# A change to a kernel

A Trainium2 kernel in Tile. Each change is traced through the code before it is run; then its result is given, and at the end why.

## The inputs

From the reference program:

~~~python
D_MODEL = 2048
BATCH = 1
SEQ = 256
DEPTH = 1
ATTN_WIDTH = D_MODEL // 2
ATTN_HEAD_DIM = 128
N_ATTN_HEADS = ATTN_WIDTH // ATTN_HEAD_DIM
SSM_WIDTH = D_MODEL - ATTN_WIDTH
SSM_HEAD_DIM = 64
N_SSM_HEADS = SSM_WIDTH // SSM_HEAD_DIM
N_SSM_GROUPS = 2
SSM_HEADS_PER_GROUP = N_SSM_HEADS // N_SSM_GROUPS
D_STATE = 128
SSM_CONV = 4
SSM_CHUNK = 256
SSM_CONV_CH = SSM_WIDTH + 2 * N_SSM_GROUPS * D_STATE
MOBA_BLOCK = 256
MOBA_TOPK = 3
MOBA_Q_CHUNK = 32
REL_BUCKETS = 32
REL_MAX_DIST = 128
FFN_DIM = 5632
FFN_CONV = 3
IN_COLS = 3 * ATTN_WIDTH + 2 * SSM_WIDTH + 2 * N_SSM_GROUPS * D_STATE + N_SSM_HEADS
EPS = 1e-6
GRID_W = 64
MEM_LEN = 256
NA_HEADS = 8
NA_HEAD_DIM = 128
NA_WIDTH = NA_HEADS * NA_HEAD_DIM
NA_ROWS_MAX = 8
NA_COLS = 16
MLA_HEADS = 8
MLA_Q_RANK = 512
MLA_KV_RANK = 256
MLA_NOPE_DIM = 128
MLA_ROPE_DIM = 64
MLA_V_DIM = 128
MLA_QK_DIM = MLA_NOPE_DIM + MLA_ROPE_DIM
MLA_WIDTH = MLA_HEADS * MLA_V_DIM
ROPE_THETA = 10000.0
Q_BLOCK = 128
X_HEADS = 4
def setup_inputs(seed=0):
    out = dict(first_inputs(seed))
    for name, value in second_inputs(seed + 1).items():
        if name != "x":
            out[name + "_2"] = value
    return out
def setup_inputs(seed=0):
    import zlib
    import numpy as np
    out = dict(_drawn_inputs(seed))
    spreads = {}
    factors = {'norm_mix_g': 2.761,
     'conv_ssm_b': 8.0,
     'd_skip': 4.111,
     'ssm_norm_g': 3.47,
     'norm_ffn_g': 3.278,
     'conv_ffn_b': 8.0,
     'ln_mix_2': 2.926,
     'q_norm_2': 8.0,
     'kv_norm_2': 4.916,
     'na_out_norm_2': 5.122,
     'mla_out_norm_2': 5.479,
     'ln_mem_2': 8.0,
     'mem_norm_2': 8.0,
     'ln_ffn_2': 5.037,
     'final_norm_2': 2.789}
    for name, (base, spread) in spreads.items():
        noise = np.random.default_rng([zlib.crc32(name.encode()), seed]).standard_normal(out[name].shape)
        drawn = base * np.exp(spread * noise) if base else spread * noise
        out[name] = __import__('jax').numpy.asarray(drawn.astype(out[name].dtype))
    for name, factor in factors.items():
        out[name] = (out[name] * factor).astype(out[name].dtype)
    return out
~~~

## The kernel

This version passes the check below. Parts that the changes do not touch are left out, as marked.

~~~python
from collections import defaultdict
from contextlib import ExitStack
import numpy as np
import concourse.bass as bass
import concourse.bacc as bacc
import concourse.tile as tile
from concourse import mybir
from concourse.bass_utils import run_bass_kernel_spmd
import concourse._compat as _compat
def _warn_once_fixed(msg, *args, **kwargs):
    kwargs.pop("level", None)
_compat.warn_once_per_call_stack = _warn_once_fixed
_compat.log.warn_once_per_call_stack = _warn_once_fixed
try:
    bass.log.warn_once_per_call_stack = _warn_once_fixed
except Exception:
    pass
F = mybir.dt.float32
R = mybir.dt.float32r
AF = mybir.ActivationFunctionType
OP = mybir.AluOpType
AX = mybir.AxisListType
PSUM = bass.MemoryType.PSUM
DRAM = bass.MemoryType.DRAM
T = 256
DM = 2048
KT = 16
NF = 44
FC = 22
EPS = 1e-6
NEG = -1e30
VECS = [
    ("mem_norm_2", 16), ("c", 16), ("norm_mix_g", 16), ("attn_norm_g", 8), ("conv_ssm_w", 48), ("conv_ssm_b", 12), ("ssm_norm_g", 8),
    ("norm_ffn_g", 16), ("conv_ffn_w", 264), ("conv_ffn_b", 88), ("final_norm_g", 16), ("ln_mix_2", 16),
    ("q_norm_2", 4), ("kv_norm_2", 2), ("na_out_norm_2", 8), ("mla_out_norm_2", 8), ("ln_mem_2", 16),
    ("ln_ffn_2", 16), ("final_norm_2", 16), ("b_ada", 96), ("d_skip", 8),
]
VOFF = {}
# ... lines 39 to 42 left out
NVEC = _o
KO_FT = [44, 40, 41, 42, 43] + list(range(24, 32))
IN1_KO = [(ft, kt) for kt in range(KT) for ft in KO_FT]
KH = KT // 2
SQ_TILES = [(ft, kt) for ft in range(16) for kt in range(KT)]
XK_TILES = [(ft, kt) for ks in (range(KH), range(KH, KT)) for ft in range(4) for kt in ks] + SQ_TILES[64:]
IN1_Z = [[(ft, kt) for ft in range(32, 40) for kt in ks] for ks in (range(KH), range(KH, KT))]
IN1_V = [[(half, kt) for half in range(2) for kt in ks] for ks in (range(KH), range(KH, KT))]
IN1_QK = [(ft, kt) for h in range(8) for ft in (h, 8 + h) for kt in range(KT)]
V_TILES = [(half, kt) for half in range(2) for kt in range(KT)]
X_TILES = [(half, kt) for half in range(4) for kt in range(KT)]
def out_tiles(lead, late, n_lead):
    t = [(ft, "b", kt) for ft in range(n_lead) for kt in lead]
    t += [(ft, "a", kt) for ft in range(n_lead) for kt in late]
    for ft in range(n_lead, 16):
        t += [(ft, "b", kt) for kt in lead] + [(ft, "a", kt) for kt in late]
    return t
OUT_TILES = out_tiles(range(8, 16), range(8), 4)
UP_TILES = [(ft, kt) for f in range(NF) for ft in (f, NF + f) for kt in range(KT)]
UP_KO = [(ft, kt) for kt in range(KT) for f in range(4) for ft in (f, NF + f)]
UP1_TILES = UP_KO + UP_TILES[len(UP_KO):]
DN_TILES = [(c, ft, kt) for c in range(NF // FC) for ft in range(16) for kt in range(c * FC, (c + 1) * FC)]
IN2_KV = [(ft, kt) for ft in (28, 29) for kt in range(KT)]
IN2_KR = [(30, kt) for kt in range(KT)]
IN2_CQ = [(ft, kt) for ft in range(24, 28) for kt in range(KT)]
IN2_QK = [(ft, kt) for h in range(8) for ft in (h, 8 + h) for kt in range(KT)]
UKV_V = [(0, 0), (0, 1), (1, 0), (1, 1)]
XO_TILES = ([(ft, kt) for ft in range(3) for kt in range(12)] + [(ft, kt) for ft in range(3) for kt in range(12, 16)]
            + [(ft, kt) for ft in range(3, 16) for kt in range(KT)])
def mla_tiles(p):
    t = [(("k", 2 * p + e), kt) for e in range(2) for kt in range(2)]
    t += [(("q", 2 * p + e), kt) for e in range(2) for kt in range(4)]
    t += [(("r", p), kt) for kt in range(4)]
    return t
class Unit:
    def __init__(self, src, width, steps):
        self.src, self.width, self.steps = src, width, steps
class Kern:
    LH = 3
    HB = 4
    RB = 5
    NPG = 39
    NHP = 10
    AR = 0.66
    PE1 = 2
    PY = 6
    PE2 = 1
    PX = 0
    GF = 14
    PE0 = 0
    CS = 2
    DTD = 8
    XD = 9
    SG = 3
    SO = 9
    CBD = 6
    ND = 3
    AX = 53
    AE = 6
    def __init__(self, ctx, tc, d, out):
        self.tc, self.nc, self.d, self.out = tc, tc.nc, d, out
        e = ctx.enter_context
        self.cst = e(tc.tile_pool(name="cst", bufs=1))
        self.rawp = e(tc.tile_pool(name="rawp", bufs=self.RB))
        self.hip = e(tc.tile_pool(name="hip", bufs=self.HB))
        self.lop = e(tc.tile_pool(name="lop", bufs=self.HB))
        self.pgp = e(tc.tile_pool(name="pgp", bufs=self.NPG))
        self.hpp = e(tc.tile_pool(name="hpp", bufs=self.NHP))
        self.kpp = e(tc.tile_pool(name="kpp", bufs=7))
        self.stp = e(tc.tile_pool(name="stp", bufs=8))
        self.drp = e(tc.tile_pool(name="drp", bufs=1, space=DRAM))
        self.mmp = e(tc.tile_pool(name="mmp", bufs=4, space=PSUM))
        self.sp = e(tc.tile_pool(name="sp", bufs=2, space=PSUM))
        self.ptp = e(tc.tile_pool(name="ptp", bufs=1, space=PSUM))
        self.op = e(tc.tile_pool(name="op", bufs=1, space=PSUM))
        e(tc.manual_schedule())
        self.now = 0
        self.due = defaultdict(list)
        self.rc, self.rb = {}, {}
        self.nsub, self.pool_every = 0, self.PE0
    def pg(self, name, shape=(128, 512), dt=F):
        return self.pgp.tile(list(shape), dt, name=name, tag="pg")
    def hp(self, name, shape=(128, 256), dt=F):
        return self.hpp.tile(list(shape), dt, name=name, tag="hp")
    def keep(self, name):
        return self.kpp.tile([128, T], F, name=name, tag="kp")
    def st(self, name, n=4):
        return self.stp.tile([128, 8], F, name=name, tag="st")[:, :n]
    def ps(self, pool, name):
        return {"mm": self.mmp, "S": self.sp, "PT": self.ptp, "O": self.op}[pool].tile([128, 512], F, name=name, tag=pool)
    def vec(self, name, i=0, n=1):
        o, _ = VOFF[name]
        return self.vecs[:, o + i:o + i + n]
    def later(self, delay, fn, *a):
        self.due[self.now + max(1, delay)].append((fn, a))
    def slot(self):
        self.now += 1
        for fn, a in self.due.pop(self.now, []):
            fn(*a)
    def flush(self):
        while self.due:
            self.slot()
    def run(self, stream, between):
# ... lines 146 to 148 left out
        for i, u in enumerate(stream):
            if isinstance(u, Unit):
                n = (len(wait) + 1) // 2
                order += wait[:n] + [(i, 0)] + wait[n:] + [(i, 1)]
                wait = []
# ... lines 154 to 158 left out
        def loads():
            while st["dma"] < len(stream) and st["live"] < self.RB:
                u = stream[st["dma"]]
                if not (isinstance(u, tuple) and u[0] == "do"):
                    r = self.rawp.tile([128, DM], F, name="raw", tag="raw")
                    src = u.src if isinstance(u, Unit) else self.d["w_ada"][u[1]]
                    if st["dma"]:
                        nc.sync.dma_start(r, src)
                    else:
                        for p, (a, b) in enumerate(((0, 512), (512, 1024), (1024, DM))):
                            nc.sync.dma_start(r[:, a:b], src[:, a:b])
                            if p == 0:
                                between()
# ... lines 172 to 176 left out
        def split_next():
# ... lines 178 to 180 left out
            if isinstance(u, Unit):
                r = raws[i][:, h * 1024:(h + 1) * 1024]
                hi = self.hip.tile([128, 1024], R, name="whi", tag="whi")
                lo = self.lop.tile([128, 1024], R, name="wlo", tag="wlo")
                self.nsub += 1
                eng = nc.gpsimd if self.pool_every and self.nsub % self.pool_every == 0 else nc.vector
                for a, b in (((0, 512), (512, 1024)) if self.nsub == 1 else ((0, 1024),)):
                    nc.scalar.activation(hi[:, a:b], r[:, a:b], AF.Copy)
                    eng.tensor_tensor(lo[:, a:b], r[:, a:b], hi[:, a:b].bitcast(F), op=OP.subtract)
                parts[i, h] = (hi, lo)
                if h == 1:
                    del raws[i]
                    st["live"] -= 1
            elif u[0] == "ada":
# ... lines 195 to 199 left out
                if h == 1:
                    del raws[i]
                    st["live"] -= 1
                    nc.vector.scalar_tensor_tensor(self.mod[:, j:j + 1], self.adot[:, 2 * j:2 * j + 1],
                                                   self.adot[:, 2 * j + 1:2 * j + 2], self.vec("b_ada", j),
                                                   op0=OP.add, op1=OP.add)
                    if u[2] is not None:
                        u[2]()
# ... lines 208 to 229 left out
    def _spans(self, keys):
        first, last = {}, {}
        for i, k in enumerate(keys):
            first.setdefault(k, i)
            last[k] = i
        return first, last
    def lin_b(self, src, tiles, act, evac, place=None, pair=False, pool=lambda b: "mm"):
        nc = self.nc
        keys = [t[:-1] for t in tiles]
        first, last = self._spans(keys)
        place = place or (lambda key: (key, 0))
        banks = {}
        def step(i):
            key, kt = keys[i], tiles[i][-1]
            def go(hi, lo):
                b, o = place(key)
                start = i == first[key] and (not pair or b not in banks)
                if b not in banks:
                    banks[b] = self.ps(pool(b), "acc")
                p = banks[b][:, o:o + T]
                a = act(kt)
                nc.tensor.matmul(p, hi, a[:, 0], start=start, stop=False, skip_group_check=pair)
                nc.tensor.matmul(p, hi, a[:, 1], start=False, stop=False, skip_group_check=pair)
                nc.tensor.matmul(p, lo, a[:, 0], start=False, stop=(i == last[key]), skip_group_check=pair)
                if i == last[key]:
                    if evac(key if len(key) > 1 else key[0], banks[b]) != "keep":
                        del banks[b]
            return go
        n = len(tiles) // 16
        assert len(tiles) == 16 * n
        return [Unit(src[u], 128, [step(u * 16 + j) for j in range(16)]) for u in range(n)]
# ... lines 261 to 267 left out
            def go(hi, lo):
                if i == first[key]:
                    accs[key] = [self.ps("mm", "acc") for _ in range(2)]
                a = act(kt)
                for tb in range(2):
                    p = accs[key][tb]
                    c = slice(tb * 128, (tb + 1) * 128)
                    nc.tensor.matmul(p, a[:, 0, c], hi, start=(i == first[key]), stop=False)
                    nc.tensor.matmul(p, a[:, 0, c], lo, start=False, stop=False)
                    nc.tensor.matmul(p, a[:, 1, c], hi, start=False, stop=(i == last[key]))
                    if i == last[key]:
                        evac(key, tb, p)
# ... lines 280 to 282 left out
    def mk_act(self, src, g=None, name="act"):
        nc = self.nc
        a = self.pg(name, (128, 2, T), R)
        if g is None:
            nc.scalar.activation(a[:, 0], src, AF.Copy)
            nc.vector.tensor_tensor(a[:, 1], src, a[:, 0].bitcast(F), op=OP.subtract)
        else:
            nc.scalar.activation(a[:, 0], src, AF.Copy, scale=g)
            nc.vector.scalar_tensor_tensor(a[:, 1], src, g, a[:, 0].bitcast(F), op0=OP.mult, op1=OP.subtract)
        return a
    def sq_add(self, sums, src, g=None, fresh=False, to=0, eng=None):
        nc = self.nc
        fresh = fresh or not sums
        t = self.hp("sq")
        if g is None:
            nc.scalar.activation(t, src, AF.Square)
        else:
            nc.scalar.activation(t, src, AF.Square, scale=g)
        if fresh:
            sums.append(t)
        else:
            (eng or nc.gpsimd).tensor_tensor(sums[to], sums[to], t, op=OP.add)
    def ms_cols(self, accs):
        nc = self.nc
        p = self.ps("S", "ssum")
        for i, sums in enumerate(accs):
            for tb in range(2):
                for j, t in enumerate(sums):
                    nc.tensor.matmul(p[:, 2 * i + tb:2 * i + tb + 1], t[:, tb * 128:(tb + 1) * 128], self.ones[:, 0:1],
                                     start=(j == 0), stop=(j == len(sums) - 1))
        return p
    def power(self, out, src):
        self.nc.gpsimd.tensor_tensor(out, src, self.mhalf, op=OP.pow)
    def spread(self, c, name, pool=None):
        nc = self.nc
        p = self.ps("S", "rsb")
        for tb in range(2):
            nc.tensor.matmul(p[:, tb * 128:(tb + 1) * 128], c[:, tb:tb + 1].to_broadcast([128, 128]), self.ident,
                             start=True, stop=True)
        o = pool or self.hp(name)
        nc.scalar.activation(o, p[:, :T], AF.Copy)
        return o
    def norm(self, key, acc, width, wait=2, keep=False, then=None):
        nc = self.nc
        p = self.ms_cols([acc])
        c = self.cst.tile([128, 2], F, name="rc_" + key)
        nc.scalar.activation(c, p[:, :2], AF.Identity, scale=1.0 / width, bias=self.eps)
        self.power(c, c)
        self.rc[key] = c
        def second():
            self.rb[key] = self.spread(c, "rb_" + key, self.keep("rb_" + key) if keep else None)
            if then:
                then()
        if wait:
            self.later(wait, second)
        else:
            second()
# ... lines 340 to 354 left out
    def p_t(self, P):
        nc = self.nc
        p = self.ps("PT", "pt")
        for kb in range(2):
            for qb in range(2):
                nc.tensor.transpose(p[:, kb * T + qb * 128:kb * T + qb * 128 + 128],
                                    P[:, qb * T + kb * 128:qb * T + kb * 128 + 128], self.ident)
        o = self.pg("ptS")
        nc.scalar.activation(o, p, AF.Copy)
        return o
    def build(self):
        nc, d = self.nc, self.d
        cst = self.cst
        self.consts = cst.tile([128, 960], F, name="consts")
        self.vecs = cst.tile([128, NVEC], F, name="vecs")
        self.mhalf = cst.tile([128, 2], F, name="mhalf")
        self.eps = cst.tile([128, 1], F, name="eps")
        self.x = cst.tile([128, KT, T], F, name="x")
        self.sc = cst.tile([128, DM], F, name="sc")
        self.adot = cst.tile([128, 192], F, name="adot")
        self.mod = cst.tile([128, 96], F, name="mod")
        self.ag = cst.tile([128, 32], F, name="ag")
        self.dtb = cst.tile([16, 1], F, name="dtb")
        self.al = cst.tile([128, 16], F, name="al")
        self.gg = cst.tile([128, 16], F, name="gg")
# ... lines 380 to 398 left out
        def load_mem(i):
            nc.sync.dma_start(memt[i], d["memT"][:, 2 * i:2 * i + 2])
        load_mem(0)
        load_mem(1)
        c = self.vec("c", 0, KT)
        nc.scalar.activation(c, c, AF.Silu)
        cb = [self.ps(pool, "cb") for pool in ("S", "S", "O", "PT")]
        for j in range(KT):
            nc.tensor.matmul(cb[j // 4][:, j % 4 * 128:j % 4 * 128 + 128], self.vec("c", j).to_broadcast([128, 128]),
                             self.ident, start=True, stop=True)
        def spread_c():
            for i in range(4):
                nc.scalar.activation(self.sc[:, i * 512:(i + 1) * 512], cb[i], AF.Copy)
        self.later(1, spread_c)
        macts = [None] * KT
        msum = []
        def mem_acts(k0):
            for kt in range(k0, k0 + 8):
                macts[kt] = self.mk_act(memt[kt // 2][:, kt % 2], self.vec("mem_norm_2", kt))
        def mem_squares(q):
            for kt in range(4 * q, 4 * q + 4):
                self.sq_add(msum, memt[kt // 2][:, kt % 2], fresh=kt < 2, to=kt % 2, eng=(nc.gpsimd, nc.vector)[kt % 2])
            if q == 3:
                self.later(4, lambda: self.norm("mem", msum, DM, wait=2, keep=True))
        def load_consts():
            nc.sync.dma_start(self.consts[:, 128:], d["consts"][:, 128:])
            nc.sync.dma_start(self.dtb, d["dt_bias"])
            nc.sync.dma_start(self.al, bass.AP(tensor=d["a_log"].tensor, offset=d["a_log"].offset, ap=[[0, 128], [1, 16]]))
            nc.sync.dma_start(self.vecs[:, 32:], d["vecs"][:, 32:])
            self.rel_load()
            self.later(30, self.rel_bias)
# ... lines 430 to 432 left out
        def load_x(i):
            nc.sync.dma_start(self.x[:, 4 * i:4 * i + 4], d["xT"][:, 4 * i:4 * i + 4])
        def square_x(q):
            for ft in range(4 * q, 4 * q + 4):
                self.sq_add(xs, self.x[:, ft])
            if q == 3:
                self.later(8, lambda: self.norm("x", xs, DM, wait=2, keep=True))
        def ada_done(ft):
            self.ada_ab(ft, 0, "norm_mix_g")
            self.later(2 if self.now > 50 else 52 + ft - self.now, self.ada_norm, ft, 0, x_acts, "x")
        ada = []
        for ft in range(16):
# ... lines 445 to 447 left out
        for ft in range(16):
            pairs.append([("ada", 48 + ft, None), ("ada", 64 + ft, lambda ft=ft: self.ada_ab(ft, 1, "norm_ffn_g"))])
        ada += sum(pairs[:16 - self.ND], [])
        last = [("ada", j, None) for j in range(80, 96)]
        mix = self.mixer1()
        head = self.mem_units(macts) + mix
        n = len(ada)
        stream = []
        def pace(i):
            a = self.AR * (min(i, self.AX) - 2)
            return a if i <= self.AX else a + (n - a) * (i - self.AX) / (len(head) - self.AE - self.AX)
        for i, u in enumerate(head):
            need = 0 if i < 32 else 2 * KH if i < 40 else min(32, 2 * ((16 * (i - 40) + 15) // 13 + 1))
            while ada and n - len(ada) < max(need, pace(i)):
                stream.append(ada.pop(0))
            stream.append(u)
            if i == 1:
                stream += [("do", lambda i=i: load_mem(i), True) for i in range(4, 8)] + [("do", lambda: mem_acts(8), False)]
            if i in (1, 2, 3):
                stream += [("do", lambda q=q: mem_squares(q), False) for q in ((0,), (1, 2), (3,))[i - 1]]
            if i == 3:
                stream.append(("do", load_consts, True))
            if 4 <= i < 8:
                stream.append(("do", lambda q=i - 4: load_x(q), True))
            if 6 <= i < 10:
                stream.append(("do", lambda q=i - 6: square_x(q), False))
            for at, every in ((50, 1), (53 + self.PY, self.PE1)):
                if i == at:
                    stream.append(("do", lambda e=every: setattr(self, "pool_every", e), False))
        assert not ada
        stream.append(("do", lambda: setattr(self, "pool_every", self.PE2), False))
        ffn = self.ffn1()
        late = sum(pairs[16 - self.ND:], [])
        for i, u in enumerate(ffn):
            if i == 8 + self.PX:
                stream.append(("do", lambda: setattr(self, "pool_every", 0), False))
            while late and i >= 8 - len(late) * 8 / (2 * self.ND):
                stream.append(late.pop(0))
            stream.append(u)
            if last and i >= self.GF and i % 2 == 1:
                stream.append(last.pop(0))
        stream += self.mixer2()
        stream += self.xattn()
        stream += self.ffn2()
        def between():
            load_mem(2)
            load_mem(3)
            mem_acts(0)
        self.run(stream, between)
        self.flush()
    def ada_ab(self, ft, which, g):
        nc = self.nc
        o = 48 * which + ft
        a = self.ag[:, 16 * which + ft:16 * which + ft + 1]
        nc.vector.scalar_tensor_tensor(a, self.mod[:, o + 16:o + 17], 1.0, self.vec(g, ft), op0=OP.add, op1=OP.mult)
    def ada_norm(self, ft, which, acts, norm):
        nc = self.nc
        rs = self.rb[norm]
        o = 48 * which + ft
        t = self.hp("nx")
        shift = self.mod[:, o:o + 1]
        nc.vector.scalar_tensor_tensor(t, self.x[:, ft], self.ag[:, 16 * which + ft:16 * which + ft + 1], rs,
                                       op0=OP.mult, op1=OP.mult)
        a = self.pg("act", (128, 2, T), R)
        nc.scalar.activation(a[:, 0], t, AF.Identity, bias=shift)
        nc.vector.scalar_tensor_tensor(a[:, 1], t, shift, a[:, 0].bitcast(F), op0=OP.add, op1=OP.subtract)
        acts[ft] = a
    def mem_units(self, macts):
        nc, d = self.nc, self.d
        self.kx = self.drp.tile([16, 128, T], F, name="kx")
        self.vx = self.drp.tile([4, 128, 2, 512], F, name="vx")
        kxs = {}
        def ev_k(ft, p):
            self.later(max(3, 20 - self.now), store_k, ft, p)
        def store_k(ft, p):
            if ft % 2 == 0:
                kxs[ft // 2] = self.pg("kxs", (128, 2, T))
            t = kxs[ft // 2]
            nc.vector.tensor_tensor(t[:, ft % 2], p[:, :T], self.rb["mem"], op=OP.mult)
            if ft % 2:
                nc.gpsimd.dma_start(self.kx[ft - 1:ft + 1].rearrange("f p t -> p f t"), t)
        def ev_v(half, tb, p):
            t = self.pg("vxs")
            nc.scalar.activation(t, p, AF.Copy, scale=self.rc["mem"][:, tb:tb + 1])
            nc.gpsimd.dma_start(self.vx[half, :, tb], t)
        act = lambda kt: macts[kt]
        return self.lin_b(d["w_xk"], XK_TILES, act, ev_k, pool=lambda b: {4: "O", 5: "PT"}.get(b[0], "mm")) + self.lin_a(d["w_xv"], X_TILES, act, ev_v)
    def rel_load(self):
        nc, d = self.nc, self.d
        self.relb = self.cst.tile([33, 8], F, name="rb")
        self.oh = self.pg("oh")
        nc.vector.memset(self.relb, NEG)
        nc.sync.dma_start(self.relb[0:32], d["rel_bias"])
        nc.sync.dma_start(self.oh[:33, :384], d["onehot"])
    def rel_bias(self):
        nc = self.nc
        p = self.ps("S", "relp")
        nc.tensor.matmul(p[:8, :384], self.relb, self.oh[:33, :384], start=True, stop=True)
        t = self.pg("relv")
        nc.scalar.activation(t[:8, :384], p[:8, :384], AF.Copy)
        self.rv = self.drp.tile([8, 384], F, name="rv")
        nc.gpsimd.dma_start(self.rv, t[:8, :384])
    def mixer1(self):
        nc, d = self.nc, self.d
        act = lambda kt: self.xa[kt]
        W = d["w_in"]
        xc, xbc, z = {}, {}, {}
        dt = {}
        def conv(i, p, t):
            w = lambda j: self.vec("conv_ssm_w", 12 * j + i)
            nc.scalar.activation(t, p[:, :T], AF.Identity, scale=w(3), bias=self.vec("conv_ssm_b", i))
            for s in range(1, 4):
                nc.vector.scalar_tensor_tensor(t[:, s:], p[:, :T - s], w(3 - s), t[:, s:], op0=OP.mult, op1=OP.add)
            self.later(2, lambda: nc.scalar.activation(t, t, AF.Silu))
        def half_page(store, key, j, name):
            if j % 2 == 0:
                store[key, j // 2] = self.pg(name, (128, 2, T))
            return store[key, j // 2][:, j % 2]
        ko = {}
        def ev_ko(ft, bank):
            if ft == 44:
                return ev_dt(ft, bank)
            if ft % 2 == 0:
                return "keep"
            ko[ft] = self.pg("ko")
            nc.scalar.activation(ko[ft], bank, AF.Copy)
            for f in (ft - 1, ft):
                self.later(2 + self.CS * (KO_FT.index(f) - 1), conv_ko, f, ko[ft][:, (f % 2) * T:(f % 2) * T + T])
        def conv_ko(f, src):
            if f < 40:
                conv(f - 24, src, half_page(xc, "x", f - 24, "xc"))
            elif f < 42:
                conv(f - 32, src, half_page(xbc, "b", f - 40, "xb"))
            else:
                conv(f - 32, src, half_page(xbc, "c", f - 42, "xcc"))
            if f == 43:
                self.later(self.CBD, cb, 0)
                self.later(self.CBD + 2, cb, 1)
        CB, X, G = {}, {}, {}
        def cb(g):
            b, c = xbc["b", 0][:, g], xbc["c", 0][:, g]
            p = self.ps("S", "cb")
            nc.tensor.matmul(p[:, :T], b[:, 0:128], c, start=True, stop=True)
            nc.tensor.matmul(p[:, T:384], b[:, 128:256], c[:, 128:256], start=True, stop=True)
            CB[g] = self.pg("cbm")
            nc.vector.tensor_tensor(CB[g][:, :T], p[:, :T], self.U, op=OP.mult)
            nc.vector.tensor_tensor(CB[g][:, T:384], p[:, T:384], self.tri, op=OP.mult)
        def ev_dt(ft, p):
            t = self.hp("dtT")
            nc.scalar.activation(t[:16], p[:16, :T], AF.Identity, bias=self.dtb)
            self.later(self.DTD, dt_nat, t)
        def dt_nat(t):
# ... lines 600 to 605 left out
            A = self.cst.tile([128, 32], F, name="A")
            D = self.cst.tile([128, 32], F, name="dtn")
# ... lines 608 to 631 left out
        def x_nat(ft):
            p = self.ps("PT", "xT")
            for tb in range(2):
                nc.tensor.transpose(p[:, tb * 128:(tb + 1) * 128], xc["x", ft // 2][:, ft % 2, tb * 128:(tb + 1) * 128],
                                    self.ident)
            o = half_page(X, "X", ft, "xn").rearrange("p (b h e) -> p b h e", b=2, h=2)
            pv = p[:, :T].rearrange("p (b h e) -> p b h e", b=2, h=2)
            for tb in range(2):
                nc.vector.tensor_tensor(o[:, tb], pv[:, tb], dt["D"][:, tb, 2 * ft:2 * ft + 2, None].to_broadcast([128, 2, 64]),
                                        op=OP.mult)
        def ev_z0(ft, p):
            nc.scalar.activation(half_page(z, "z", ft - 32, "zs"), p[:, :T], AF.Copy)
        def ev_z(ft, p):
            t = z["z", (ft - 32) // 2][:, ft % 2]
            nc.vector.tensor_tensor(t, p[:, :T], t, op=OP.add)
            if ft == 39:
                self.later(2, silu_z)
        ready = []
        def silu_z():
            for i in range(4):
                nc.scalar.activation(z["z", i], z["z", i], AF.Silu)
            for i, ft in enumerate(ready):
                self.later(2 + 2 * i, gate_y, ft)
            ready.append(None)
            self.later(16, load_bias, 0)
        def seg_m(h):
            G["M", h] = M = self.hp("segM", (128, 2, 128))
            for tb in range(2):
                nc.scalar.activation(M[:, tb], self.strict, AF.Copy, scale=dt["A"][:, tb, h:h + 1])
        def seg(h):
            A, M = dt["A"], G.pop(("M", h))
            p = self.ps("S", "seg")
            nc.tensor.matmul(p[:, :T], M[:, 0], self.U, start=True, stop=False)
            nc.tensor.matmul(p[:, 128:T], A[:, 1, h:h + 1].to_broadcast([128, 128]), self.tri, start=False, stop=True)
            nc.tensor.matmul(p[:, T:384], M[:, 1], self.tri, start=True, stop=True)
            G[h] = self.pg("G")
            g = G[h][:, :384]
            nc.scalar.activation(g, p[:, :384], AF.Exp)
            nc.gpsimd.tensor_tensor(g, g, CB[h // 8][:, :384], op=OP.mult)
# ... lines 671 to 685 left out
        def gate_y(ft):
            zt = z["z", ft // 2][:, ft % 2]
            nc.gpsimd.tensor_tensor(zt, zt, xc["x", ft // 2][:, ft % 2], op=OP.mult)
            gi = ft // 4
            self.sq_add(gsum.setdefault(gi, []), zt, fresh=ft % 4 == 3)
            if ft % 4 == 3:
                self.later(6, group_norm, gi)
        def group_norm(gi):
            self.norm("ssm%d" % gi, gsum[gi], 512, wait=3, then=lambda: group_acts(gi))
        def group_acts(gi):
            rs = self.rb["ssm%d" % gi]
            for i in range(4):
                ft = 4 * gi + i
                zt = z["z", ft // 2][:, ft % 2]
                nc.gpsimd.tensor_tensor(zt, zt, rs, op=OP.mult)
                self.later(2 + 2 * i, ssm_act, ft, zt)
        def ssm_act(ft, zt):
            sacts[8 + ft] = self.mk_act(zt, self.vec("ssm_norm_g", ft))
        V, q = {}, {}
        def ev_v0(half, tb, p):
            V[tb, half] = self.pg("v")
            nc.scalar.activation(V[tb, half], p, AF.Copy)
        def ev_v(half, tb, p):
            nc.vector.tensor_tensor(V[tb, half], p, V[tb, half], op=OP.add)
        def ev_qk(ft, p):
            t = self.hp("qk")
            nc.scalar.activation(t, p[:, :T], AF.Copy, scale=128 ** -0.5 if ft < 8 else 1.0)
            q[ft] = t
            if ft < 7:
                load_bias(ft + 1)
            if ft >= 8:
                self.later(2, scores, ft - 8)
        def load_bias(h):
            q["b", h] = b = self.hp("relb")
            rv = self.rv
            nc.gpsimd.dma_start(b, bass.AP(tensor=rv.tensor, offset=rv.offset + h * 384, ap=[[1, 128], [1, T]]))
        def scores(h):
            qt, kt_, b = q.pop(h), q.pop(8 + h), q.pop(("b", h))
            p = self.ps("S", "s")
            nc.tensor.matmul(p[:, 0:128], self.J, b[:, 128:256], start=True, stop=False)
            nc.tensor.matmul(p[:, 0:128], qt[:, 0:128], kt_[:, 0:128], start=False, stop=True)
            nc.tensor.matmul(p[:, 128:384], self.J, b, start=True, stop=False)
            nc.tensor.matmul(p[:, 128:384], qt[:, 128:256], kt_, start=False, stop=True)
            P = self.pg("P")
            self.soft(p, P, [(0, 128), (128, 384)])
            self.later(4 if h == 7 else 6, trans, h, P)
        def trans(h, P):
            p = self.ps("PT", "pt")
            for i in range(3):
                nc.tensor.transpose(p[:, i * 128:(i + 1) * 128], P[:, i * 128:(i + 1) * 128], self.ident)
            o = self.pg("ptS")
            nc.scalar.activation(o[:, :384], p[:, :384], AF.Copy)
            self.later(2 if h == 7 else 3, pv, h, o)
        asum = []
        def pv(h, o):
            p = self.ps("O", "o")
            c = slice((h % 4) * 128, (h % 4) * 128 + 128)
            nc.tensor.matmul(p[:, :T], V[0, h // 4][:, c], o[:, :T], start=True, stop=False)
            nc.tensor.matmul(p[:, 128:T], V[1, h // 4][:, c], o[:, T:384], start=False, stop=True)
            self.sq_add(asum, p[:, :T], fresh=h == 7)
            sacts[h] = self.mk_act(p[:, :T], self.vec("attn_norm_g", h))
            if h == 7:
                self.later(1, lambda: self.norm("attn", asum, 1024, wait=1, keep=True))
# ... lines 749 to 780 left out
        def ev_up(ft, p):
            t = self.hp("up")
            w = lambda j: self.vec("conv_ffn_w", 88 * j + ft)
            nc.scalar.activation(t, p[:, :T], AF.Identity, scale=w(2), bias=self.vec("conv_ffn_b", ft))
            for s in (1, 2):
                nc.vector.scalar_tensor_tensor(t[:, s:], p[:, :T - s], w(2 - s), t[:, s:], op0=OP.mult, op1=OP.add)
            self.later(2, gate, ft, t)
        def gate(ft, t):
            if ft < NF:
                nc.scalar.activation(t, t, AF.Silu)
                tmp[ft] = t
            else:
                nc.vector.tensor_tensor(t, t, tmp.pop(ft - NF), op=OP.mult)
                self.later(1, product, ft - NF, t)
        def product(f, t):
            gt[f] = self.mk_act(t)
        def ev_ko(ft, bank):
            if ft < NF:
                return "keep"
            t = self.pg("ko")
            nc.scalar.activation(t, bank, AF.Copy)
            f = ft - NF
            self.later(2 + 3 * f, ev_up, f, t[:, :T])
            self.later(3 + 3 * f, ev_up, ft, t[:, T:])
        self.s12 = ([], [])
        self.xa3 = {}
        def ev_dn(key, p):
            c, ft = key
            x = self.x[:, ft]
            nc.vector.scalar_tensor_tensor(x, p[:, :T], self.mod[:, 80 + ft:81 + ft], x, op0=OP.mult, op1=OP.add)
            if c == NF // FC - 1:
                if ft == 0:
                    nc.vector.tensor_tensor(self.gg, self.vec("final_norm_g", 0, 16), self.vec("ln_mix_2", 0, 16), op=OP.mult)
                self.later(1 if ft == 15 else 2, squares, ft, x)
        def squares(ft, x):
            self.sq_add(self.s12[0], x, fresh=ft == 15)
            self.sq_add(self.s12[1], x, self.vec("final_norm_g", ft), fresh=ft == 15)
            self.xa3[ft] = self.mk_act(x, self.gg[:, ft:ft + 1])
            if ft == 15:
                self.later(2, self.two_norms)
# ... lines 821 to 828 left out
    def two_norms(self):
        nc = self.nc
        p = self.ms_cols([self.s12[0], self.s12[1]])
        c = self.cst.tile([128, 8], F, name="rc_two")
# ... lines 833 to 835 left out
        nc.vector.tensor_tensor(c[:, 2:4], c[:, 2:4], c[:, 0:2], op=OP.mult)
        nc.vector.tensor_scalar(c[:, 2:4], c[:, 2:4], EPS, None, op0=OP.add)
        self.power(c[:, 2:4], c[:, 2:4])
        nc.vector.tensor_tensor(c[:, 4:6], c[:, 2:4], c[:, 0:2], op=OP.mult)
        self.rs12c = c[:, 4:6]
        def second():
            self.rs12 = self.spread(c[:, 4:6], "", self.keep("rs12"))
            self.rsf = self.spread(c[:, 0:2], "", self.keep("rsf"))
        self.later(1, second)
    def mixer2(self):
        nc, d = self.nc, self.d
        W = d["w_in_2"]
# ... lines 848 to 851 left out
        def ev_kv(ft, p):
            i = ft - 28
            t = self.hp("ckv")
            nc.vector.tensor_tensor(t, p[:, :T], self.rs12, op=OP.mult)
            kva[i] = self.mk_act(t, self.vec("kv_norm_2", i))
            self.sq_add(sums["kv"], t, fresh=True)
            if i == 1:
                self.later(3, kv_norm)
        def kv_norm():
            self.norm("kv", sums["kv"], 256, keep=True)
            for ft in range(KT):
                self.later(8 + ft, x_b, ft)
        def x_b(ft):
            x = self.x[:, ft]
            nc.vector.scalar_tensor_tensor(x, x, self.vec("final_norm_g", ft), self.rsf, op0=OP.mult, op1=OP.mult)
        def rope(src, dst):
            p = self.ps("O", "sw")
            nc.tensor.matmul(p[:, :T], self.perm, src, start=True, stop=True)
            t = self.hp("sw")
            nc.vector.tensor_tensor(t, p[:, :T], st["sin"], op=OP.mult)
            nc.vector.tensor_tensor(dst, src, st["cos"], op=OP.mult)
            nc.vector.tensor_tensor(dst, dst, t, op=OP.add)
        def ev_kr(ft, p):
            cs = self.pg("cossin", (128, 2, T))
            nc.gpsimd.dma_start(cs, d["cossin"])
            st["cos"], st["sin"] = cs[:, 0], cs[:, 1]
            t = self.hp("kr0")
            nc.vector.tensor_tensor(t, p[:, :T], self.rs12, op=OP.mult)
            st["kr"] = self.keep("kr")
            self.later(2, rope, t, st["kr"])
        def ev_cq(ft, p):
            i = ft - 24
            t = self.hp("cq")
            nc.vector.tensor_tensor(t, p[:, :T], self.rs12, op=OP.mult)
            cqa[i] = self.mk_act(t, self.vec("q_norm_2", i))
            self.sq_add(sums["cq"], t, fresh=i == 3)
            if i == 3:
                self.later(3, lambda: self.norm("q", sums["cq"], 512, keep=True))
        V, Vm, q = {}, {}, {}
        oacts = {}
        def ev_v(half, tb, p):
            V[tb, half] = self.pg("vna")
            nc.scalar.activation(V[tb, half], p, AF.Copy, scale=self.rs12c[:, tb:tb + 1])
        def ev_vm(half, tb, p):
            if half == 1 and tb == 0:
                load_bias(0)
            Vm[tb, half] = self.pg("vmla")
            nc.scalar.activation(Vm[tb, half], p, AF.Copy, scale=self.rc["kv"][:, tb:tb + 1])
        def trans(h, P, V_, kt, g, who):
            o = self.p_t(P)
            self.later(2, pv, h, o, V_, kt, g, who)
        def pv(h, o, V_, kt, g, who):
            p = self.ps("O", "o")
            c = slice((h % 4) * 128, (h % 4) * 128 + 128)
            nc.tensor.matmul(p[:, :T], V_[0, h // 4][:, c], o[:, :T], start=True, stop=False)
            nc.tensor.matmul(p[:, :T], V_[1, h // 4][:, c], o[:, T:], start=False, stop=True)
            st["n", who] = st.get(("n", who), 0) + 1
            self.sq_add(sums[who], p[:, :T], fresh=st["n", who] == 8)
            oacts[kt] = self.mk_act(p[:, :T], self.vec(g, h))
            if st["n", who] == 8:
                self.later(1, out_norm, who)
        def out_norm(who):
            self.norm(who, sums[who], 1024, wait=1, keep=True)
        def ev_pair(key, p):
            what, h = key
            t = self.hp("mla" + what)
            nc.vector.tensor_tensor(t, p[:, :T], self.rb["kv" if what == "k" else "q"], op=OP.mult)
            q["m" + what, h] = t
            if what == "r":
                self.later(1, rope, t, t2 := self.hp("qr"))
                q["qr", h] = t2
                for e in range(2):
                    self.later(4 + 3 * e, mla_scores, 2 * h + e)
        def mla_scores(h):
            k_, q_, qr = q.pop(("mk", h)), q.pop(("mq", h)), q["qr", h // 2]
            q.pop(("mr", h // 2), None)
            e = h % 2
            s = slice(64 * e, 64 * e + 64)
            p = self.ps("S", "s")
            for qb in range(2):
                c = slice(qb * 128, qb * 128 + 128)
                o = p[:, qb * T:(qb + 1) * T]
                nc.tensor.matmul(o, q_[:, c], k_, start=True, stop=False)
                nc.tensor.matmul(o, qr[s, c], st["kr"][s, :], start=False, stop=True)
            P = self.pg("P")
            self.soft(p, P, [(0, T), (T, 2 * T)], sc=192 ** -0.5)
            self.later(4, trans, h, P, Vm, 8 + h, "mla_out_norm_2", "mlas")
        def ev_qk(ft, p):
            t = self.hp("qk")
            if ft < 8:
                nc.vector.scalar_tensor_tensor(t, p[:, :T], 128 ** -0.5, self.rs12, op0=OP.mult, op1=OP.mult)
            else:
                nc.vector.tensor_tensor(t, p[:, :T], self.rs12, op=OP.mult)
            q["n", ft] = t
            if ft < 7:
                load_bias(ft + 1)
            if ft >= 8:
                self.later(2, na_scores, ft - 8)
        def load_bias(h):
            q["nb", h] = b = self.pg("nab", (128, 2, 4, 64))
            rp = d["rpb"]
            for r in range(4):
                nc.gpsimd.dma_start(b[64 * (r % 2):64 * (r % 2) + 64, r // 2],
                                    bass.AP(tensor=rp.tensor, offset=rp.offset + (h * 15 + 7 - r) * 127,
                                            ap=[[1, 64], [127, 4], [1, 64]]))
            self.later(4, mask_bias, b)
        def mask_bias(b):
            bv = b.rearrange("p a b c -> p (a b) c")
            nc.gpsimd.tensor_tensor(bv, bv, self.namask[:, None, :].to_broadcast([128, 8, 64]), op=OP.add)
        def na_scores(h):
            q_, k_, b = q.pop(("n", h)), q.pop(("n", 8 + h)), q.pop(("nb", h))
            p = self.ps("S", "s")
            for qb in range(2):
                o = p[:, qb * T:(qb + 1) * T]
                nc.tensor.matmul(o, self.J2, b[:, qb].rearrange("p b c -> p (b c)"), start=True, stop=False)
                nc.tensor.matmul(o, q_[:, qb * 128:qb * 128 + 128], k_, start=False, stop=True)
            P = self.pg("P")
            self.soft(p, P, [(0, T), (T, 2 * T)])
            self.later(4, trans, h, P, V, h, "na_out_norm_2", "nas")
# ... lines 971 to 985 left out
        def ev_out(key, bank):
            ft, grp = key
            if grp == "b":
                return "keep"
            x = self.x[:, ft]
            t, u = self.hp("mixt"), self.hp("mixu")
            nc.vector.tensor_tensor(t, bank[:, 0:T], self.rb["mlas"], op=OP.mult)
            nc.vector.tensor_tensor(u, bank[:, T:], self.rb["nas"], op=OP.mult)
            nc.vector.tensor_tensor(t, t, u, op=OP.add)
            nc.vector.tensor_tensor(x, x, t, op=OP.add)
            self.next_act(ft, self.s3, self.xa4, "ln_mem_2")
        units += self.lin_b(d["w_out_2"], OUT_TILES, lambda kt: oacts[kt], ev_out,
                            place=lambda key: (key[0], 0 if key[1] == "b" else T))
        return units
    def next_act(self, ft, s, acts, g):
        x = self.x[:, ft]
        last = ft == 15
        def go():
            self.sq_add(s, x, fresh=last)
            acts[ft] = self.mk_act(x, self.vec(g, ft))
        if last:
            go()
            self.later(2, lambda: self.norm(g, s, DM, wait=1, keep=True))
        else:
            self.later(2, go)
    def xattn(self):
        nc, d = self.nc, self.d
        q, kv, oacts = {}, {}, {}
        def ev_q(ft, p):
            h, j = divmod(ft, 4)
            if j % 2 == 0:
                q[h, j // 2] = self.pg("xq", (128, 2, T))
            nc.vector.tensor_tensor(q[h, j // 2][:, j % 2], p[:, :T], self.rb["ln_mem_2"], op=OP.mult)
            if j == 0:
                load(h)
            if j == 3:
                self.later(2, scores, h)
        def load(h):
            for i in range(2):
                kv["k", h, i] = self.pg("kxl", (128, 2, T))
                nc.gpsimd.dma_start(kv["k", h, i], self.kx[4 * h + 2 * i:4 * h + 2 * i + 2].rearrange("f p t -> p f t"))
            for tb in range(2):
                kv["v", h, tb] = self.pg("vxl")
                nc.gpsimd.dma_start(kv["v", h, tb], self.vx[h, :, tb])
        def scores(h):
            p = self.ps("S", "s")
            for qb in range(2):
                for j in range(4):
                    nc.tensor.matmul(p[:, qb * T:(qb + 1) * T], q[h, j // 2][:, j % 2, qb * 128:qb * 128 + 128],
                                     kv["k", h, j // 2][:, j % 2], start=(j == 0), stop=(j == 3))
            P = self.pg("P")
            self.soft(p, P, [(0, T), (T, 2 * T)], sc=512 ** -0.5)
            self.later(5, trans, h, P)
        def trans(h, P):
            o = self.p_t(P)
            for i in range(2):
                self.later(2 + i, pv, h, o, i)
        def pv(h, o, i):
            p = self.ps("O" if i == 0 else "PT", "o")
            for j in range(2):
                c = slice((2 * i + j) * 128, (2 * i + j) * 128 + 128)
                for tb in range(2):
                    nc.tensor.matmul(p[:, j * T:(j + 1) * T], kv["v", h, tb][:, c], o[:, tb * T:(tb + 1) * T],
                                     start=(tb == 0), stop=(tb == 1))
            for j in range(2):
                oacts[4 * h + 2 * i + j] = self.mk_act(p[:, j * T:(j + 1) * T])
        self.s4, self.xa5 = [], {}
        def ev_o(ft, p):
            x = self.x[:, ft]
            nc.vector.tensor_tensor(x, p[:, :T], x, op=OP.add)
            self.next_act(ft, self.s4, self.xa5, "ln_ffn_2")
        return (self.lin_b(d["w_xq"], SQ_TILES, lambda kt: self.xa4[kt], ev_q)
                + self.lin_b(d["w_xo"], XO_TILES, lambda kt: oacts[kt], ev_o))
    def ffn2(self):
        nc, d = self.nc, self.d
        gt, tmp = {}, {}
        def ev_up(ft, p):
            t = self.hp("up")
            nc.vector.tensor_tensor(t, p[:, :T], self.rb["ln_ffn_2"], op=OP.mult)
            self.later(2, gate, ft, t)
        def gate(ft, t):
            if ft < NF:
                nc.scalar.activation(t, t, AF.Silu)
                tmp[ft] = t
            else:
                nc.vector.tensor_tensor(t, t, tmp.pop(ft - NF), op=OP.mult)
                self.later(1, product, ft - NF, t)
        def product(f, t):
            gt[f] = self.mk_act(t)
        fs = []
        def ev_dn(key, p):
            c, ft = key
            x = self.x[:, ft]
            nc.vector.tensor_tensor(x, p[:, :T], x, op=OP.add)
            if c == NF // FC - 1:
                self.sq_add(fs, x, fresh=ft == 15)
                if ft == 15:
                    self.norm("fin", fs, DM, wait=0)
                    rs = self.rb["fin"]
                    for k in range(KT):
                        y = self.x[:, k]
                        nc.vector.scalar_tensor_tensor(y, y, self.vec("final_norm_2", k), rs, op0=OP.mult, op1=OP.mult)
                        if k % 4 == 3:
                            nc.sync.dma_start(self.out[:, k - 3:k + 1], self.x[:, k - 3:k + 1])
        up = self.lin_b(d["w_gu"], UP_TILES, lambda kt: self.xa5[kt], ev_up)
        dn = self.lin_b(d["w_down_2"], DN_TILES, lambda kt: gt[kt], ev_dn)
        units = []
        for c in range(NF // FC):
            units += up[2 * FC * c:2 * FC * (c + 1)] + dn[FC * c:FC * (c + 1)]
        return units
def _units_b(w, tiles):
    k, n = w.shape
    w4 = w.reshape(k // 128, 128, n // 128, 128)
    kt = np.array([t[-1] for t in tiles])
    ft = np.array([t[-2] for t in tiles])
    b = w4[kt, :, ft, :]
    return np.ascontiguousarray(b.reshape(-1, 16, 128, 128).transpose(0, 2, 1, 3)).reshape(-1, 128, 2048)
def _units_a(w, tiles):
    k, n = w.shape
    w4 = w.reshape(k // 128, 128, n // 512, 512)
    kt = np.array([t[1] for t in tiles])
    h = np.array([t[0] for t in tiles])
    b = w4[kt, :, h, :]
    return np.ascontiguousarray(b.reshape(-1, 4, 128, 512).transpose(0, 2, 1, 3)).reshape(-1, 128, 2048)
def _cols(v):
    return v.reshape(-1, 128).T
def _feat(x):
    return np.ascontiguousarray(x.T.reshape(-1, 128, x.shape[0]).transpose(1, 0, 2))
# ... lines 1114 to 1185 left out
def kernel(**inputs):
    arrays = _layout({k: np.asarray(v) for k, v in inputs.items()})
    nc = bacc.Bacc("TRN2", target_bir_lowering=False, num_devices=1)
    d = {k: nc.dram_tensor("in_" + k, v.shape, F, kind="ExternalInput").ap() for k, v in arrays.items()}
    out = nc.dram_tensor("out", (128, KT, T), F, kind="ExternalOutput").ap()
    with tile.TileContext(nc) as tc:
        with ExitStack() as ctx:
            Kern(ctx, tc, d, out).build()
    r = run_bass_kernel_spmd(nc, [{"in_" + k: v for k, v in arrays.items()}], core_ids=[0])
    y = r.results[0]["out"]
    return np.ascontiguousarray(y.transpose(1, 0, 2).reshape(DM, T).T)[None]
~~~

## The check

Each version is built for the chip and then run in the instruction-level simulator with its race detector on. The run must end, and the outputs must be finite and agree with the reference within bounds. A version can fail by a data race, a semaphore race, a deadlock, NaN or inf, wrong values, a read of memory that it has not written, or a refusal by the build. The simulator fills memory that was never written with NaN and refuses most reads of bytes that still belong to an earlier tile. Tile gives a tile its slot at its first write; tiles of one tag take their slots in the order in which the code first writes them, while other ready work may be reordered; a deadlock over slots is found when the kernel is built. The race detector takes semaphore waits and drains, with what follows from them, as order. Queue order serves between TensorE's matmuls and transposes, except in the row-tile case below; on another engine it does not order a compute instruction's write after an earlier compute instruction's read, whatever the distance. It also counts as data races, when nothing orders them, two engines on one PSUM bank and 32-partition quadrant, reads included; two matmuls from different row tiles of one tiling mode into one bank and quadrant; and two Pool instructions in which different Q7 cores both read or both write the same 16 partitions, the cores being counted from each operand's start partition. A wait on an engine's compute instruction covers its earlier compute instructions. Most reads of SBUF or PSUM bytes last written under another tensor's name are refused, padding included.

## Change 1, to the kernel above

~~~diff
--- before.py
+++ after.py
@@ -83,21 +83,23 @@
     RB = 5
     NPG = 39
     NHP = 10
-    AR = 0.66
+    AR = 0.64
     PE1 = 2
     PY = 6
     PE2 = 1
     PX = 0
     GF = 14
-    PE0 = 0
+    PE0 = 4
+    RL = 2
+    ML = 4
     CS = 2
     DTD = 8
     XD = 9
     SG = 3
     SO = 9
     CBD = 6
-    ND = 3
-    AX = 53
+    ND = 5
+    AX = 58
     AE = 6
     def __init__(self, ctx, tc, d, out):
         self.tc, self.nc, self.d, self.out = tc, tc.nc, d, out
@@ -119,6 +121,7 @@
         self.now = 0
         self.due = defaultdict(list)
         self.rc, self.rb = {}, {}
+        self.modulated = set()
         self.nsub, self.pool_every = 0, self.PE0
     def pg(self, name, shape=(128, 512), dt=F):
         return self.pgp.tile(list(shape), dt, name=name, tag="pg")
@@ -481,7 +484,7 @@
         for i, u in enumerate(ffn):
             if i == 8 + self.PX:
                 stream.append(("do", lambda: setattr(self, "pool_every", 0), False))
-            while late and i >= 8 - len(late) * 8 / (2 * self.ND):
+            while late and i >= 7 - len(late) * 7 / (2 * self.ND):
                 stream.append(late.pop(0))
             stream.append(u)
             if last and i >= self.GF and i % 2 == 1:
@@ -499,9 +502,11 @@
         nc = self.nc
         o = 48 * which + ft
         a = self.ag[:, 16 * which + ft:16 * which + ft + 1]
+        self.modulated.add((which, ft))
         nc.vector.scalar_tensor_tensor(a, self.mod[:, o + 16:o + 17], 1.0, self.vec(g, ft), op0=OP.add, op1=OP.mult)
     def ada_norm(self, ft, which, acts, norm):
         nc = self.nc
+        assert (which, ft) in self.modulated
         rs = self.rb[norm]
         o = 48 * which + ft
         t = self.hp("nx")
@@ -918,10 +923,10 @@
             nc.vector.tensor_tensor(t, p[:, :T], self.rb["kv" if what == "k" else "q"], op=OP.mult)
             q["m" + what, h] = t
             if what == "r":
-                self.later(1, rope, t, t2 := self.hp("qr"))
+                self.later(self.RL, rope, t, t2 := self.hp("qr"))
                 q["qr", h] = t2
                 for e in range(2):
-                    self.later(4 + 3 * e, mla_scores, 2 * h + e)
+                    self.later(self.ML + 3 * e, mla_scores, 2 * h + e)
         def mla_scores(h):
             k_, q_, qr = q.pop(("mk", h)), q.pop(("mq", h)), q["qr", h // 2]
             q.pop(("mr", h // 2), None)
@@ -1079,14 +1084,15 @@
             nc.vector.tensor_tensor(x, p[:, :T], x, op=OP.add)
             if c == NF // FC - 1:
                 self.sq_add(fs, x, fresh=ft == 15)
+                nc.scalar.activation(x, x, AF.Copy, scale=self.vec("final_norm_2", ft))
                 if ft == 15:
                     self.norm("fin", fs, DM, wait=0)
                     rs = self.rb["fin"]
-                    for k in range(KT):
-                        y = self.x[:, k]
-                        nc.vector.scalar_tensor_tensor(y, y, self.vec("final_norm_2", k), rs, op0=OP.mult, op1=OP.mult)
-                        if k % 4 == 3:
-                            nc.sync.dma_start(self.out[:, k - 3:k + 1], self.x[:, k - 3:k + 1])
+                    for a, b, eng in ((0, 1, nc.vector), (1, 3, nc.vector), (12, 16, nc.gpsimd), (3, 6, nc.vector), (6, 9, nc.vector),
+                                      (9, 12, nc.vector)):
+                        y = self.x[:, a:b]
+                        eng.tensor_tensor(y, y, rs[:, None, :].to_broadcast([128, b - a, T]), op=OP.mult)
+                        nc.sync.dma_start(self.out[:, a:b], y)
         up = self.lin_b(d["w_gu"], UP_TILES, lambda kt: self.xa5[kt], ev_up)
         dn = self.lin_b(d["w_down_2"], DN_TILES, lambda kt: gt[kt], ev_dn)
         units = []
~~~

### Trace

1. The diff, hunk by hunk.
   - Constants: `AR` 0.66→0.64, `PE0` 0→4, `ND` 3→5, `AX` 53→58, new `RL=2`, `ML=4`. These touch the unit order, the engine that writes `wlo`, and delays.
   - `self.modulated`: a Python set, no device memory.
   - Late loop: `7 - len(late) * 7 / (2 * self.ND)` in place of the same form with 8.
   - `ada_ab` records `(which, ft)`, and `ada_norm` asserts it.
   - `ev_pair`: rope one slot later, scores still at +4 and +7; tag `hp`, bank `O`.
   - `ffn2.ev_dn`: an in-place ScalarE scale of `x[:, ft]` by `final_norm_2`.
   - Final loop: six multiplies by `rs`, one on GpSimd, and six stores.

2. `PE0 = 4`. `eng = nc.gpsimd if self.pool_every and self.nsub % self.pool_every == 0`. For nsub 1, 2, 3 the engine is vector; for nsub 4 it is gpsimd, then 8, 12 and so on until unit 50 sets `pool_every` to 1 and unit 59 sets it to `PE1 = 2`. The operands are `r`, `hi` and `lo`, all SBUF tiles. The Trainium skill bars GpSimd from PSUM only, so the operand is legal. All operands start at partition 0 and span 128, so each Q7 core stays on its own 16 partitions in consecutive Pool instructions. `lo` (tag `wlo`, 4 slots) is written before its matmuls read it, and Tile's dependency tracking orders the Pool write against TensorE.

3. Can the Pool queue now block in a cycle? Early Pool work includes `sq_add`, the `kx` and `vx` stores, and now some subtractions. Under `manual_schedule` each of these waits on things written earlier in the code (raw load, `hi`, `store_k`'s vector write). A subtraction placed behind a store waits for that store's producer, which itself comes earlier in the code. No edge points forward, so no cycle arises from this.

4. Pace of the first 32 ada units. Mem units are 256/16 + 64/4 = 32. The Z and V halves are read as units 32 to 39 from the `need` expression, and the KO units are 40 to 52 (13·16/16).
   - i=32: need 16, pace 0.64·30 = 19.2, so 20 are popped.
   - i=39: pace 23.68.
   - i=50: need 28, pace 30.72, so 31 are popped.
   - i=51: need 2·(191//13+1) = 30, pace 31.36, so 32 are popped.
   - i=52: need 32, already met.
   
   kt=15 first appears at KO tile 195, in unit 52. Its modulation was finished before unit 51 splits its second half, and `ada_done` then delays the act by 2 slots. The splitter runs ahead of consumption (`LH = 3`; the body of `run` is left out), so the act is written before its reader. The `need` bound alone would have allowed it a unit later. For the remaining units, pace reaches n at i = len(head) − 6, so `assert not ada` holds.

5. Late loop, `ND = 5`. `late` holds 10 entries, the pairs for ft 11 to 15. Thresholds: len 10→0, 9→0.7, 8→1.4, 7→2.1, 6→2.8, 5→3.5, 4→4.2, 3→4.9, 2→5.6, 1→6.3. They are popped before units 0, 1, 2, 3, 3, 4, 5, 5, 6, 7. So ft 11 is complete before unit 1, 12 before 3, 13 before 4, 14 before 5, 15 before 7. With `UP_KO` each unit covers two kt: ft 11 is wanted in unit 5, 12 and 13 in unit 6, 14 and 15 in unit 7.

6. Is ft 15 too late? In the old form 8 − 8/6 = 6.67 also put the last entry before unit 7, so its place is unchanged. Keeping 8 with ND 5 would have given 7.2, that is unit 8, after its use; the 7 is what closes that. One entry is two halves, laid out as half 0, (7,0), half 1, (7,1), and kt 15 belongs to the second half of unit 7.

7. Does the new assert fire? It fires if `ada_norm(ft, 1)` is called before `ada_ab(ft, 1)`. The calls for which=1 lie in left-out lines, so their slots cannot be counted. ft 13 moves from before unit 2 to before unit 4, and ft 14 from 4 to 5, both still ahead of units 6 and 7. If the ada halves take slots of their own, ten entries where six stood shift ft 15 in slots too. This remains open, as an exception at build, with no printed line that makes it happen.

8. `RL = 2`. `t` is written in `ev_pair` at slot s, `rope` runs at s+2, and `mla_scores` at s+4 and s+7. `t2` is first written inside `rope`, ahead of the scores that read `qr[s, c]`. `t` keeps its `hp` slot one slot longer: k, k, q, q, r are five tiles of ten, and `qr` and `sw` make seven at the rope itself, the same as at +1. What neighbours add depends on the left-out interleaving of units. The `O` bank has one buffer, and rope's use ends at its `sin` multiply, before any later `pv` in code order.

9. In-place scale in `ev_dn`. Order for one ft: vector writes x = p + x; `sq_add` squares x on ScalarE into an `hp` tile; then `nc.scalar.activation(x, x, AF.Copy, scale=...)`. The square reads the unscaled x, so the RMS sum is right. The write after a read on the same engine needs tracked order: x is a tile, and Tile tracks such dependencies through its access history. `Copy` with a [128,1] scale already occurs in `mk_act`. The branch runs only for `c == NF // FC - 1`, c = 1, once for each ft, so no column is scaled twice. `next_act` readers of x ran two slots after `ev_o`, long before.

10. Final loop. Spans 0–1, 1–3, 12–16, 3–6, 6–9, 9–12 cover 0 to 15 once. `rs` is the [128, 256] `hp` tile from `spread` with `wait=0`, so it is written before use, and no later `hp` tile takes its slot. `rs[:, None, :].to_broadcast([128, b - a, T])` matches y at 1, 2, 3 and 4 columns. y·rs with y = x·g equals the former product up to rounding. GpSimd reads x and `rs`, both SBUF. Its slice 12–16 is disjoint from vector's slices; both engines only read `rs`. ft 15 was scaled just before, and its order to the Pool multiply follows from the tracked write. Each store reads exactly the y its multiply wrote. The port pair shared by DVE and GpSimd costs time only.

11. Weighing. No step gave a certain fault. The riskiest new access is the read of `ag` for (ft, 1) in `ada_norm` with five late pairs; the threshold 7 − 0.7 = 6.3 places ft 15 where it stood before. The second is `hp` pressure in the unseen mixer2 order. The forecast is that the version passes, with what risk remains lying in a build-time stop.

Verdict before the run: it passes the check (chance of passing: 80 in 100).

### Result

The version passed the check.

## Why change 1 passed

A near version read memory that it had not written, or went out of bounds:

~~~text
RuntimeError: Attempt to read data for sbuf tensor ag_103 (id: 14) accessed memory that's uninitialized
~~~

From that version to this one:

~~~diff
--- before.py
+++ after.py
@@ -91,5 +91,5 @@
     GF = 14
     PE0 = 4
-    RL = 1
+    RL = 2
     ML = 4
     CS = 2
@@ -122,4 +122,5 @@
         self.due = defaultdict(list)
         self.rc, self.rb = {}, {}
+        self.modulated = set()
         self.nsub, self.pool_every = 0, self.PE0
     def pg(self, name, shape=(128, 512), dt=F):
@@ -484,5 +485,5 @@
             if i == 8 + self.PX:
                 stream.append(("do", lambda: setattr(self, "pool_every", 0), False))
-            while late and i >= 8 - len(late) * 8 / (2 * self.ND):
+            while late and i >= 7 - len(late) * 7 / (2 * self.ND):
                 stream.append(late.pop(0))
             stream.append(u)
@@ -502,7 +503,9 @@
         o = 48 * which + ft
         a = self.ag[:, 16 * which + ft:16 * which + ft + 1]
+        self.modulated.add((which, ft))
         nc.vector.scalar_tensor_tensor(a, self.mod[:, o + 16:o + 17], 1.0, self.vec(g, ft), op0=OP.add, op1=OP.mult)
     def ada_norm(self, ft, which, acts, norm):
         nc = self.nc
+        assert (which, ft) in self.modulated
         rs = self.rb[norm]
         o = 48 * which + ft
@@ -1086,5 +1089,6 @@
                     self.norm("fin", fs, DM, wait=0)
                     rs = self.rb["fin"]
-                    for a, b, eng in ((0, 2, nc.vector), (12, 16, nc.gpsimd), (2, 5, nc.vector), (5, 8, nc.vector), (8, 12, nc.vector)):
+                    for a, b, eng in ((0, 1, nc.vector), (1, 3, nc.vector), (12, 16, nc.gpsimd), (3, 6, nc.vector), (6, 9, nc.vector),
+                                      (9, 12, nc.vector)):
                         y = self.x[:, a:b]
                         eng.tensor_tensor(y, y, rs[:, None, :].to_broadcast([128, b - a, T]), op=OP.mult)
~~~

The easiest place to break was the modulation column `ag` for `(1, 15)`, because `ND = 5` leaves ten late entries for `ffn1` instead of six.

In the near version, `i >= 8 - len(late) * 8 / (2 * self.ND)` gives the last entry a threshold of 8 − 0.8 = 7.2, so it enters before unit 8. `UP_KO` puts two kt in each unit, so unit 7 already needs kt 14 and 15. `ada_norm` read `ag` in code order before `ada_ab` had written it. Tile orders accesses by the code's order, so it cannot repair a read written first. The message names `ag_103` as uninitialized. Column 31 of `ag` (16 · 1 + 15, that of `(1, 15)`) is only the likely one, since the message gives no column and the `ada_norm` calls for which=1 are left out.

This version's `7 - len(late) * 7 / (2 * self.ND)` gives 7 − 0.7 = 6.3. The last entry stands before unit 7, where the earlier `ND = 3` put it (6.67), and kt 15 falls in unit 7's second half. `assert (which, ft) in self.modulated` would stop the build on a misordering, and it did not fire.

The rule comes from the code (write order) and the message.

On a chip. No chip run of this version is shown, and a pass in the simulator leaves that open.

The trace in hindsight. The forecast was right. Step 6 decided it: it works out 7.2 for the old 8 with `ND = 5`, places it at unit 8, after use, and names the 7 as the closing term. That is the near version's fault. Step 5's ten thresholds and unit numbers recount correctly.

Step 9 is false in "`next_act` readers of x ran two slots after `ev_o`": for ft 15 the code has `if last: go()`, with no delay. Those readers still precede `ffn2.ev_dn`.

Step 7 rested on left-out lines, and step 8 on unseen interleaving. The passing run settles both: the assert did not fire, and neither `hp` slots nor bank `O` deadlocked. Step 6's half order rests partly on left-out lines of `run`.

To carry over. When a change alters how many producer units are spread ahead of consumer units, recompute the last producer's threshold and compare it with the unit that first needs its column, because Tile orders only what the code writes first.
